# A change to a kernel

A Trainium2 kernel in Tile for eight cores. Each change is traced through the code before it is run; then its result is given, and at the end why.

## The reference

~~~python
import jax, jax.numpy as jnp
from jax import lax
import numpy as np
D_MODEL = 2048
BATCH = 1
SEQ = 256
DEPTH = 1
CHUNK = 64
N_LEFT_CHUNKS = 8
BAND = (N_LEFT_CHUNKS + 1) * CHUNK
ATT_WIDTH = D_MODEL // 2
ATT_HEADS = 8
ATT_HEAD_DIM = ATT_WIDTH // ATT_HEADS
MAX_REL = 128
REL_SIZE = 2 * MAX_REL + 1
GRN_WIDTH = D_MODEL - ATT_WIDTH
GRN_HEADS = 8
GRN_KEY_DIM = GRN_WIDTH // GRN_HEADS
GRN_VAL_DIM = GRN_WIDTH // GRN_HEADS
MIX_WIDTH = ATT_WIDTH + GRN_WIDTH
IN_COLS = 3 * ATT_WIDTH + 4 * GRN_WIDTH
D_FF = -(-8 * D_MODEL // (3 * 256)) * 256
EPS = 1e-6
kernel_name = "hybrid_chunk_attn_hgrn2_block"
def rmsnorm(x, gain):
    xf = x.astype(jnp.float32)
    y = xf * lax.rsqrt(jnp.mean(xf * xf, axis=-1, keepdims=True) + EPS)
    return (y * gain.astype(jnp.float32)).astype(x.dtype)
def chunk_band_attention(q, k, v, rel_bias):
    B, S, H, Dh = q.shape
    n_chunks = S // CHUNK
    qc = q.reshape(B, n_chunks, CHUNK, H, Dh)
    pad = ((0, 0), (N_LEFT_CHUNKS * CHUNK, 0), (0, 0), (0, 0))
    kp = jnp.pad(k, pad).reshape(B, n_chunks + N_LEFT_CHUNKS, CHUNK, H, Dh)
    vp = jnp.pad(v, pad).reshape(B, n_chunks + N_LEFT_CHUNKS, CHUNK, H, Dh)
    band_idx = jnp.arange(n_chunks)[:, None] + jnp.arange(N_LEFT_CHUNKS + 1)[None, :]
    kb = kp[:, band_idx].reshape(B, n_chunks, BAND, H, Dh)
    vb = vp[:, band_idx].reshape(B, n_chunks, BAND, H, Dh)
    scores = jnp.einsum('bcqhd,bckhd->bhcqk', qc, kb,
                        preferred_element_type=jnp.float32) * (Dh ** -0.5)
    dist = N_LEFT_CHUNKS * CHUNK + jnp.arange(CHUNK)[:, None] - jnp.arange(BAND)[None, :]
    rel_idx = jnp.clip(dist, -MAX_REL, MAX_REL) + MAX_REL
    bias = rel_bias.astype(jnp.float32)[:, rel_idx]
    scores = scores + bias[None, :, None]
    key_chunk = (jnp.arange(n_chunks)[:, None] - N_LEFT_CHUNKS
                 + jnp.arange(BAND)[None, :] // CHUNK)
    valid = key_chunk >= 0
    scores = jnp.where(valid[None, None, :, None, :], scores, jnp.finfo(jnp.float32).min)
    p = jax.nn.softmax(scores, axis=-1).astype(v.dtype)
    out = jnp.einsum('bhcqk,bckhd->bcqhd', p, vb)
    return out.reshape(B, S, H, Dh)
def hgrn2_mixer(q_raw, f_raw, i_val, g_raw, lb, gnorm_gain):
    B, S, _ = q_raw.shape
    n_chunks = S // CHUNK
    dtype = q_raw.dtype
    q = jax.nn.silu(q_raw.astype(jnp.float32))
    lbf = lb.astype(jnp.float32)
    f = lbf + (1.0 - lbf) * jax.nn.sigmoid(f_raw.astype(jnp.float32))
    k = 1.0 - f
    shp_k = (B, n_chunks, CHUNK, GRN_HEADS, GRN_KEY_DIM)
    q = q.reshape(shp_k)
    k = k.reshape(shp_k)
    b = jnp.cumsum(jnp.log(f).reshape(shp_k), axis=2)
    b_last = b[:, :, -1:]
    v = i_val.astype(jnp.float32).reshape(B, n_chunks, CHUNK, GRN_HEADS, GRN_VAL_DIM)
    q_dec = q * jnp.exp(b)
    a = jnp.einsum('bcthk,bcshk->bchts', q_dec, k * jnp.exp(-b))
    causal = jnp.tril(jnp.ones((CHUNK, CHUNK), dtype=bool))
    a = jnp.where(causal, a, 0.0)
    o_intra = jnp.einsum('bchts,bcshv->bcthv', a, v)
    u = jnp.einsum('bcshk,bcshv->bchkv', k * jnp.exp(b_last - b), v)
    decay = jnp.exp(b_last[:, :, 0])
    def step(state, inp):
        u_c, d_c = inp
        return d_c[..., None] * state + u_c, state
    s0 = jnp.zeros((B, GRN_HEADS, GRN_KEY_DIM, GRN_VAL_DIM), jnp.float32)
    _, s_start = lax.scan(step, s0, (jnp.swapaxes(u, 0, 1), jnp.swapaxes(decay, 0, 1)))
    s_start = jnp.swapaxes(s_start, 0, 1)
    o_inter = jnp.einsum('bcthk,bchkv->bcthv', q_dec, s_start)
    o = (o_intra + o_inter).reshape(B, S, GRN_HEADS, GRN_VAL_DIM)
    o = o * lax.rsqrt(jnp.mean(o * o, axis=-1, keepdims=True) + EPS) * gnorm_gain.astype(jnp.float32)
    o = o.reshape(B, S, GRN_HEADS * GRN_VAL_DIM) * jax.nn.silu(g_raw.astype(jnp.float32))
    return o.astype(dtype)
def setup_float32(seed: int = 0) -> dict:
    key = jax.random.key(0)
    ks = jax.random.split(key, 16)
    f32 = jnp.float32
    x = jax.random.normal(ks[0], (BATCH, SEQ, D_MODEL), f32)
    norm1_gain = 1.0 + 0.02 * jax.random.normal(ks[1], (DEPTH, D_MODEL), f32)
    w_in = jax.random.normal(ks[2], (DEPTH, D_MODEL, IN_COLS), f32) * D_MODEL ** -0.5
    rel_bias = 0.1 * jax.random.normal(ks[3], (DEPTH, ATT_HEADS, REL_SIZE), f32)
    lower_bounds = 0.1 * jax.random.normal(ks[4], (DEPTH + 1, GRN_WIDTH), f32)
    grn_norm_gain = 1.0 + 0.02 * jax.random.normal(ks[5], (DEPTH, GRN_VAL_DIM), f32)
    attn_out_gain = 1.0 + 0.02 * jax.random.normal(ks[6], (DEPTH, ATT_WIDTH), f32)
    w_out = jax.random.normal(ks[7], (DEPTH, MIX_WIDTH, D_MODEL), f32) * MIX_WIDTH ** -0.5
    norm2_gain = 1.0 + 0.02 * jax.random.normal(ks[8], (DEPTH, D_MODEL), f32)
    w_gate = jax.random.normal(ks[9], (DEPTH, D_MODEL, D_FF), f32) * D_MODEL ** -0.5
    w_up = jax.random.normal(ks[10], (DEPTH, D_MODEL, D_FF), f32) * D_MODEL ** -0.5
    w_down = jax.random.normal(ks[11], (DEPTH, D_FF, D_MODEL), f32) * D_FF ** -0.5
    final_gain = 1.0 + 0.02 * jax.random.normal(ks[12], (D_MODEL,), f32)
    return {"x": x, "norm1_gain": norm1_gain, "w_in": w_in, "rel_bias": rel_bias,
            "lower_bounds": lower_bounds, "grn_norm_gain": grn_norm_gain,
            "attn_out_gain": attn_out_gain, "w_out": w_out, "norm2_gain": norm2_gain,
            "w_gate": w_gate, "w_up": w_up, "w_down": w_down, "final_gain": final_gain}
def reference_float32(x, norm1_gain, w_in, rel_bias, lower_bounds, grn_norm_gain, attn_out_gain,
              w_out, norm2_gain, w_gate, w_up, w_down, final_gain):
    B, S, _ = x.shape
    lb_all = jnp.cumsum(jax.nn.softmax(lower_bounds.astype(jnp.float32), axis=0), axis=0)
    for l in range(DEPTH):
        h = rmsnorm(x, norm1_gain[l])
        proj = h @ w_in[l]
        o1 = ATT_WIDTH
        q_a = proj[..., 0:o1].reshape(B, S, ATT_HEADS, ATT_HEAD_DIM)
        k_a = proj[..., o1:2 * o1].reshape(B, S, ATT_HEADS, ATT_HEAD_DIM)
        v_a = proj[..., 2 * o1:3 * o1].reshape(B, S, ATT_HEADS, ATT_HEAD_DIM)
        base = 3 * ATT_WIDTH
        q_r = proj[..., base:base + GRN_WIDTH]
        f_r = proj[..., base + GRN_WIDTH:base + 2 * GRN_WIDTH]
        i_r = proj[..., base + 2 * GRN_WIDTH:base + 3 * GRN_WIDTH]
        g_r = proj[..., base + 3 * GRN_WIDTH:base + 4 * GRN_WIDTH]
        attn = chunk_band_attention(q_a, k_a, v_a, rel_bias[l]).reshape(B, S, ATT_WIDTH)
        attn = rmsnorm(attn, attn_out_gain[l])
        rec = hgrn2_mixer(q_r, f_r, i_r, g_r, lb_all[l], grn_norm_gain[l])
        mixed = jnp.concatenate([attn, rec.astype(attn.dtype)], axis=-1)
        x = x + (mixed @ w_out[l]).astype(x.dtype)
        h2 = rmsnorm(x, norm2_gain[l])
        ff = jax.nn.silu(h2 @ w_gate[l]) * (h2 @ w_up[l])
        x = x + (ff @ w_down[l]).astype(x.dtype)
    return rmsnorm(x, final_gain)
_drawn_inputs = setup_float32
def setup_float32(seed=0):
    import zlib
    import numpy as np
    out = dict(_drawn_inputs(seed))
    spreads = {}
    factors = {'lower_bounds': 8.0,
     'grn_norm_gain': 6.814,
     'attn_out_gain': 4.566,
     'norm2_gain': 4.718,
     'final_gain': 2.903}
    for name, (base, spread) in spreads.items():
        noise = np.random.default_rng([zlib.crc32(name.encode()), seed]).standard_normal(out[name].shape)
        drawn = base * np.exp(spread * noise) if base else spread * noise
        out[name] = __import__('jax').numpy.asarray(drawn.astype(out[name].dtype))
    for name, factor in factors.items():
        out[name] = (out[name] * factor).astype(out[name].dtype)
    return out
def setup_inputs():
    return {k: jnp.asarray(v).astype(jnp.bfloat16) for k, v in setup_float32(0).items()}
def reference(**inputs):
    out = reference_float32(**{k: v.astype(jnp.float32) for k, v in inputs.items()})
    return jax.tree.map(lambda v: v.astype(jnp.bfloat16), out)
~~~

## The kernel

This version passes the check below.

~~~python
import concourse.bass as bass
from concourse import mybir
BF = mybir.dt.bfloat16
F32 = mybir.dt.float32
U8 = mybir.dt.uint8
ACT = mybir.ActivationFunctionType
ALU = mybir.AluOpType
AXX = mybir.AxisListType.X
EPS = 1e-6
G8 = [list(range(8))]
A8 = ("core_a", "core_b", "hbm")
SCALE = 128 ** -0.5
def input_shard_spec():
    return {
        "rel_bias": (None, A8, None),
        "lower_bounds": (None, A8),
        "attn_out_gain": (None, A8),
        "w_out": (None, None, A8),
        "norm2_gain": (None, A8),
        "w_gate": (None, None, A8),
        "w_up": (None, None, A8),
        "w_down": (None, None, A8),
        "final_gain": (A8,),
    }
def kernel(tc, ins, outs):
    nc = tc.nc
    with tc.sbuf_pool(name="sb", bufs=1) as sb, tc.psum_pool(name="ps", bufs=8) as pp:
        _body(tc, nc, ins, outs, sb, pp)
def _body(tc, nc, ins, outs, sb, pp):
    def bank(dt=F32):
        return pp.tile([128, 512 if dt == F32 else 1024], dt, name="bank", tag="bank")
    def T(name, shape, dt=BF, tag=None):
        return sb.tile(shape, dt, name=name, **({"tag": tag} if tag else {}))
    V, A, P, PE, SP = nc.vector, nc.scalar, nc.gpsimd, nc.tensor, nc.sync
    A.preload_act_table_set("natural_log_exp_and_others")
    x = ins["x"][0]
    xs = T("xs", [128, 2, 2048])
    xsf = xs[:].rearrange("p h c -> p (h c)")
    xv = x.rearrange("(h p) c -> p h c", p=128)
    pid = SP.partition_id()
    par = pid % 2
    pr = pid // 2
    wv = ins["w_in"][0].rearrange("(k p) c -> p k c", p=128)
    winb = T("winb", [128, 3, 16, 256])
    win = [winb[:, r] for r in range(3)]
    wg_own = T("wgown", [128, 16, 128])
    tbase = [4096 - par * 1024, par * 1024, 5120 - par * 3072]
    qoff = [((pr + 3 - r) % 4) * 256 for r in range(3)]
    col = [SP.snap(tbase[r] + qoff[r]) for r in range(3)]
    gcol = SP.snap(pid * 128 + 6144)
    def load_win(r, k0, k1):
        SP.dma_start(out=win[r][:, k0:k1, :], in_=wv[:, k0:k1, bass.ds(col[r], 256)])
    for c in range(4):
        SP.dma_start(out=xs[:, :, c * 512:(c + 1) * 512], in_=xv[:, :, c * 512:(c + 1) * 512])
        load_win(0, 4 * c, 4 * c + 4)
    for r in (1, 2):
        for c in range(4):
            load_win(r, 4 * c, 4 * c + 4)
    xown_s = T("xown_s", [128, 2, 256])
    SP.dma_start(out=xown_s[:], in_=xv[:, :, bass.ds(SP.snap(pid * 256), 256)])
    for c in range(2):
        SP.dma_start(out=wg_own[:, 8 * c:8 * c + 8, :], in_=wv[:, 8 * c:8 * c + 8, bass.ds(gcol, 128)])
    wo = T("wo", [128, 16, 256])
    wov = ins["w_out"][0].rearrange("(k p) c -> p k c", p=128)
    for c in range(4):
        SP.dma_start(out=wo[:, 4 * c:4 * c + 4, :], in_=wov[:, 4 * c:4 * c + 4, :])
    wgu = T("wgu", [128, 16, 2, 704])
    gv = ins["w_gate"][0].rearrange("(k p) c -> p k c", p=128)
    uv = ins["w_up"][0].rearrange("(k p) c -> p k c", p=128)
    for c in range(8):
        SP.dma_start(out=wgu[:, 2 * c:2 * c + 2, 0, :], in_=gv[:, 2 * c:2 * c + 2, :])
        SP.dma_start(out=wgu[:, 2 * c:2 * c + 2, 1, :], in_=uv[:, 2 * c:2 * c + 2, :])
    wl = xsf[:, 0:2048].rearrange("p (k c) -> p k c", k=16)
    wd = winb[:].rearrange("p r k c -> p (r k c)").rearrange("p (r b c) -> p r b c", r=8, b=6)
    dv = ins["w_down"][0].rearrange("(r q) c -> r q c", q=704)
    g1 = T("g1", [128, 16])
    A.dma_start(out=g1[:], in_=ins["norm1_gain"][0].rearrange("(k p) -> p k", p=128))
    lbr = T("lbr", [128, 2])
    A.dma_start(out=lbr[:], in_=ins["lower_bounds"].rearrange("r p -> p r"))
    gn = T("gn", [128, 1])
    A.dma_start(out=gn[:], in_=ins["grn_norm_gain"].rearrange("o p -> p o"))
    ag = T("ag", [128, 1])
    A.dma_start(out=ag[:], in_=ins["attn_out_gain"].rearrange("o p -> p o"))
    g2 = T("g2", [128, 2])
    A.dma_start(out=g2[:], in_=ins["norm2_gain"][0].rearrange("(b p) -> p b", p=128))
    fg = T("fg", [128, 256])
    fgsrc = ins["final_gain"]
    A.dma_start(out=fg[:], in_=fgsrc[:].rearrange("(o c) -> o c", o=1).broadcast_to([128, 256]))
    rext = nc.dram_tensor("rext", [512], BF)
    rb = ins["rel_bias"][0]
    P.dma_start(out=rext[0:257].rearrange("(o c) -> o c", o=1), in_=rb[0:1, 0:257])
    P.dma_start(out=rext[257:512].rearrange("(c o) -> c o", o=1), in_=rb[0:1, 256:257].broadcast_to([255, 1]))
    hk = T("hk", [128, 2, 128])
    for b in range(2):
        src = rext[1 + 128 * b:1 + 128 * b + 128]
        hsrc = bass.AP(tensor=src.tensor, offset=src.offset, ap=[[1, 128], [1, 128]])
        P.dma_start(out=hk[:, b, :], in_=hsrc)
    identf = T("identf", [128, 128], F32)
    P.memset(identf[:], 0.0)
    P.affine_select(out=identf[:], in_=identf[:], compare_op=ALU.not_equal, fill=1.0, base=0,
                    pattern=[[-1, 128]], channel_multiplier=1)
    ident = T("ident", [128, 128])
    V.tensor_copy(ident[:], identf[:])
    anti = T("anti", [128, 128])
    P.memset(anti[:], 0.0)
    P.affine_select(out=anti[:], in_=anti[:], compare_op=ALU.not_equal, fill=128 ** 0.5, base=-127,
                    pattern=[[1, 128]], channel_multiplier=1)
    ones = T("ones", [128, 128])
    V.memset(ones[:], 1.0)
    ones8 = T("ones8", [8, 128], F32)
    V.memset(ones8[:], 1.0)
    mq = T("mq", [1, 128])
    V.memset(mq[:], 0.0)
    V.memset(mq[:, 0:64], 1.0)
    mk = T("mk", [1, 128])
    V.memset(mk[:], 0.0)
    V.memset(mk[:, 64:128], -1e30)
    cmf = T("cmf", [128, 128], F32)
    V.memset(cmf[:], 1.0)
    P.affine_select(out=cmf[:], in_=cmf[:], compare_op=ALU.is_ge, fill=0.0, base=0,
                    pattern=[[1, 128]], channel_multiplier=-1)
    cm = T("cm", [128, 128], U8)
    V.tensor_copy(cm[:], cmf[:])
    V.memset(cm[0:64, 64:128], 0)
    cmask = T("cmask", [128, 256], F32)
    V.memset(cmask[:], 1.0)
    for c in range(4):
        V.memset(cmask[:, 64 * c:64 * c + 1], 0.0)
    lbe = T("lbe", [128, 4], F32)
    V.tensor_tensor(lbe[:, 0:1], lbr[:, 1:2], lbr[:, 0:1], op=ALU.subtract)
    A.activation(lbe[:, 0:1], lbe[:, 0:1], ACT.Exp)
    V.tensor_scalar(lbe[:, 0:1], lbe[:, 0:1], 1.0, None, op0=ALU.add)
    V.reciprocal(lbe[:, 1:2], lbe[:, 0:1])
    V.tensor_scalar(lbe[:, 2:3], lbe[:, 1:2], -1.0, 1.0, op0=ALU.mult, op1=ALU.add)
    gnf = T("gnf", [128, 1], F32)
    V.tensor_copy(gnf[:], gn[:])
    agf = T("agf", [128, 1], F32)
    V.tensor_copy(agf[:], ag[:])
    epsb = T("epsb", [128, 1], F32)
    V.memset(epsb[:], EPS)
    def rsqrt_mean(out, in_, n, tmp):
        p = out.shape[0]
        A.activation(tmp, in_, ACT.Ln, bias=epsb[0:p, :], scale=1.0 / n)
        A.activation(out, tmp, ACT.Exp, scale=-0.5)
    xtb = T("xtb", [128, 2064], F32)
    xt = xtb[:, 0:2048].bitcast(BF).rearrange("p (k t) -> p k t", k=16)
    ss1 = T("ss1", [128, 2, 4], F32)
    junk = T("junk", [128, 512])
    for c in range(4):
        pt = bank(BF)
        ptv = pt[:].rearrange("p (k h t) -> p k h t", k=4, h=2)
        for k in range(4):
            for h in range(2):
                cc = (4 * c + k) * 128
                PE.transpose(ptv[:, k, h, :], xs[:, h, cc:cc + 128], ident[:])
        V.tensor_tensor(xt[:, 4 * c:4 * c + 4, :], pt[:].rearrange("p (k t) -> p k t", k=4),
                        g1[:, 4 * c:4 * c + 4].unsqueeze(2).broadcast_to([128, 4, 256]), op=ALU.mult)
        for h in range(2):
            A.activation(junk[:], xs[:, h, c * 512:(c + 1) * 512], ACT.Square, accum_out=ss1[:, h, c:c + 1])
    s1 = T("s1", [128, 2], F32)
    V.tensor_reduce(s1[:], ss1[:], axis=AXX, op=ALU.add)
    rs1 = T("rs1", [128, 2], F32)
    s1t = T("s1t", [128, 2], F32)
    rsqrt_mean(rs1[:], s1[:], 2048, s1t[:])
    rbp = bank()
    for h in range(2):
        PE.matmul(rbp[:, h * 128:(h + 1) * 128], lhsT=rs1[:, h:h + 1].broadcast_to([128, 128]),
                  rhs=identf[:], start=True, stop=True)
    rbc = T("rbc", [128, 256], F32)
    A.copy(rbc[:], rbp[:, 0:256])
    xo = T("xo", [128, 2, 2, 128], F32)
    vpid = V.partition_id()
    vpr = vpid // 2
    vq = [V.snap(((vpr + 3 - r) % 4) * 2) for r in range(3)]
    vp = [V.snap(((vpr + r + 1) % 4) * 2) for r in range(3)]
    sndb = T("sndb", [128, 3, 8, 256])
    rcvb = T("rcvb", [128, 3, 8, 256])
    snd = [sndb[:, r] for r in range(3)]
    rcv = [rcvb[:, r] for r in range(3)]
    loc = [T(f"loc{r}", [128, 2, 256]) for r in range(3)]
    for r in range(3):
        P.memset(snd[r], 0.0)
    mx = [T(f"mx{h}", [128, 2, 128]) for h in range(2)]
    mall = [T(f"mall{h}", [128, 8, 2, 128]) for h in range(2)]
    sa = [T(f"sa{h}", [1, 128], F32) for h in range(2)]
    saall = [T(f"saall{h}", [8, 128], F32) for h in range(2)]
    x2g = [T(f"x2g{h}", [128, 2, 128]) for h in range(2)]
    h2 = [T(f"h2{h}", [128, 8, 2, 128]) for h in range(2)]
    sx = [T(f"sx{h}", [1, 128], F32) for h in range(2)]
    sxall = [T(f"sxall{h}", [8, 128], F32) for h in range(2)]
    ff = [T(f"ff{h}", [128, 6, 128]) for h in range(2)]
    fall = [b[:].rearrange("p a b c -> p (a b c)")[:, 0:5120].rearrange("p (r b t) -> p r b t", r=8, b=5)
            for b in (sndb, rcvb)]
    fall5 = [wg_own[0:64, 8 * h:8 * h + 8, :] for h in range(2)]
    fin = [T(f"fin{h}", [128, 129], F32) for h in range(2)]
    finall = [xtb[:, 1032 * h:1032 * h + 1032].rearrange("p (r c) -> p r c", r=8) for h in range(2)]
    shared = [t[:] for t in [sndb, rcvb] + mall + saall + h2 + sxall + [wg_own, xtb]]
    with tc.collective(replica_groups=G8, shared_outs=shared, sems=17) as cc:
        sem = iter(cc.sems)
        def gather(dst, src, pattern="R p f -> S p R f", a2a=False):
            s = next(sem)
            kw = {"rearrange": pattern} if a2a else {"repeat": pattern}
            inc = cc.remote_dma_broadcast_einops(dst, src, remote_sem=s, **kw)
            cc.wait_inc(s, inc, acquire=[dst])
        for r in range(3):
            pj = bank()
            for b in range(2):
                for k in range(16):
                    PE.matmul(pj[:, b * 256:(b + 1) * 256], lhsT=win[r][:, k, b * 128:(b + 1) * 128],
                              rhs=xt[:, k, :], start=(k == 0), stop=(k == 15))
            V.tensor_tensor(snd[r][:, bass.ds(vq[r], 2), :], pj[:].rearrange("p (b t) -> p b t", b=2),
                            rbc[:].unsqueeze(1).broadcast_to([128, 2, 256]), op=ALU.mult)
            gather(rcv[r][:], snd[r][:], "R p S f -> S p R f", a2a=True)
        pxo = bank(BF)
        for h in range(2):
            for b in range(2):
                PE.transpose(pxo[:, (2 * h + b) * 128:(2 * h + b + 1) * 128],
                             xown_s[:, h, b * 128:(b + 1) * 128], ident[:])
        V.tensor_copy(xo[:].rearrange("p a b t -> p (a b t)"), pxo[:, 0:512])
        fq = T("fq", [128, 2, 256], F32)
        V.tensor_scalar(fq[:], rcv[0][:, bass.ds(vp[0], 2), :], -40.0, None, op0=ALU.max)
        def sigmoid(out, in_, tmp):
            A.activation(tmp, in_, ACT.Exp, scale=-1.0)
            A.activation(tmp, tmp, ACT.Ln, bias=1.0)
            A.activation(out, tmp, ACT.Exp, scale=-1.0)
        fs = T("fs", [128, 256], F32)
        tmp0 = T("tmp0", [128, 256], F32)
        sigmoid(fs[:], fq[:, 0, :], tmp0[:])
        ft = T("ft", [128, 256], F32)
        V.tensor_scalar(ft[:], fs[:], lbe[:, 2:3], lbe[:, 1:2], op0=ALU.mult, op1=ALU.add)
        kt = T("kt", [128, 256], F32)
        V.tensor_scalar(kt[:], ft[:], -1.0, 1.0, op0=ALU.mult, op1=ALU.add)
        lf = T("lf", [128, 256], F32)
        A.activation(lf[:], ft[:], ACT.Ln)
        bt = T("bt", [128, 256], F32)
        V.tensor_tensor_scan(bt[:], cmask[:], lf[:], 0.0, op0=ALU.mult, op1=ALU.add)
        qs = T("qs", [128, 256], F32)
        tmp1 = T("tmp1", [128, 256], F32)
        sigmoid(qs[:], fq[:, 1, :], tmp1[:])
        eb = T("eb", [128, 256], F32)
        A.activation(eb[:], bt[:], ACT.Exp)
        enb = T("enb", [128, 256], F32)
        A.activation(enb[:], bt[:], ACT.Exp, scale=-1.0)
        qf = T("qf", [128, 256], F32)
        V.tensor_tensor(qf[:], rcv[0][:, bass.ds(vp[0] + 1, 1), :].rearrange("p o t -> p (o t)"), qs[:], op=ALU.mult)
        qd = T("qd", [128, 256])
        V.tensor_tensor(qd[:], qf[:], eb[:], op=ALU.mult)
        kdf = T("kdf", [128, 256], F32)
        V.tensor_tensor(kdf[:], kt[:], enb[:], op=ALU.mult)
        kd = T("kd", [128, 256])
        A.copy(kd[:], kdf[:])
        kl = T("kl", [128, 256])
        ebl = eb[:].rearrange("p (c t) -> p c t", c=4)[:, :, 63:64]
        V.tensor_tensor(kl[:].rearrange("p (c t) -> p c t", c=4), kdf[:].rearrange("p (c t) -> p c t", c=4),
                        ebl.broadcast_to([128, 4, 64]), op=ALU.mult)
        klp = bank(BF)
        for h in range(2):
            PE.transpose(klp[:, h * 128:(h + 1) * 128], kl[:, h * 128:(h + 1) * 128], ident[:])
        klt = T("klt", [128, 2, 128])
        V.tensor_copy(klt[:].rearrange("p h k -> p (h k)"), klp[:, 0:256])
        at = T("at", [128, 2, 128])
        V.memset(at[:], 0.0)
        for h in range(2):
            ap_ = bank()
            PE.matmul(ap_[:, 0:128], lhsT=kd[:, h * 128:(h + 1) * 128], rhs=qd[:, h * 128:(h + 1) * 128],
                      start=True, stop=True)
            V.copy_predicated(at[:, h, :], cm[:], ap_[:, 0:128])
        V.tensor_copy(loc[1][:], rcv[1][:, bass.ds(vp[1], 2), :])
        qa, ka = loc[1][:, 0, :], loc[1][:, 1, :]
        pts = []
        for h in range(2):
            nk = 128 * (h + 1)
            sc = bank()
            for kb in range(h + 1):
                o = sc[:, kb * 128:(kb + 1) * 128]
                PE.matmul(o, lhsT=qa[:, h * 128:(h + 1) * 128], rhs=ka[:, kb * 128:(kb + 1) * 128],
                          start=True, stop=False)
                PE.matmul(o, lhsT=hk[:, h - kb, :], rhs=anti[:], start=False, stop=(kb != h))
                if kb == h:
                    PE.matmul(o, lhsT=mq[:], rhs=mk[:], start=False, stop=True)
            nm = T(f"nm{h}", [128, 1], F32)
            V.tensor_reduce(nm[:], sc[:, 0:nk], axis=AXX, op=ALU.max, negate=True)
            V.tensor_scalar(nm[:], nm[:], SCALE, None, op0=ALU.mult)
            pe_ = T(f"pe{h}", [128, nk], F32)
            rsum = T(f"rsum{h}", [128, 1], F32)
            A.activation(pe_[:], sc[:, 0:nk], ACT.Exp, bias=nm[:], scale=SCALE, accum_out=rsum[:])
            rinv = T(f"rinv{h}", [128, 1], F32)
            V.reciprocal(rinv[:], rsum[:])
            pb = T(f"pb{h}", [128, nk])
            V.tensor_scalar(pb[:], pe_[:], rinv[:], None, op0=ALU.mult)
            ptp = bank(BF)
            for kb in range(h + 1):
                PE.transpose(ptp[:, kb * 128:(kb + 1) * 128], pb[:, kb * 128:(kb + 1) * 128], ident[:])
            pt_ = T(f"pt{h}", [128, nk])
            A.copy(pt_[:], ptp[:, 0:nk])
            pts.append(pt_)
        gp = bank()
        for k in range(16):
            PE.matmul(gp[:, 0:256], lhsT=wg_own[:, k, :], rhs=xt[:, k, :], start=(k == 0), stop=(k == 15))
        gr = T("gr", [128, 256], F32)
        V.tensor_tensor(gr[:], gp[:, 0:256], rbc[:], op=ALU.mult)
        gc = T("gc", [128, 256], F32)
        V.tensor_scalar(gc[:], gr[:], -40.0, None, op0=ALU.max)
        gsg = T("gsg", [128, 256], F32)
        tmp2 = T("tmp2", [128, 256], F32)
        sigmoid(gsg[:], gc[:], tmp2[:])
        sg = T("sg", [128, 256], F32)
        V.scalar_tensor_tensor(sg[:], in0=gr[:], scalar=gnf[:], in1=gsg[:], op0=ALU.mult, op1=ALU.mult)
        for r in range(8):
            SP.dma_start(out=wd[:, r, 0:5, :], in_=dv[r, 0:640, :].rearrange("(b p) c -> p b c", p=128))
        SP.dma_start(out=wd[0:64, :, 5, :], in_=dv[:, 640:704, :].rearrange("r p c -> p r c"))
        V.tensor_copy(loc[2][:], rcv[2][:, bass.ds(vp[2], 2), :])
        vtp = bank(BF)
        for i in range(2):
            for h in range(2):
                PE.transpose(vtp[:, (2 * i + h) * 128:(2 * i + h + 1) * 128],
                             loc[2][:, i, h * 128:(h + 1) * 128], ident[:])
        vt = T("vt", [128, 2, 2, 128])
        V.tensor_copy(vt[:].rearrange("p a b c -> p (a b c)"), vtp[:, 0:512])
        vi, va = vt[:, 0], vt[:, 1]
        sts = [None]
        stf = None
        for c in range(3):
            up = bank()
            lo = 64 * (c % 2)
            PE.matmul(up[:, 0:128], lhsT=klt[lo:lo + 64, c // 2, :], rhs=vi[lo:lo + 64, c // 2, :],
                      start=True, stop=True)
            sb_ = T(f"stb{c}", [128, 128])
            if c == 0:
                nstf = T(f"stf{c}", [128, 128], F32)
                V.tensor_copy(nstf[:], up[:, 0:128])
            else:
                nstf = T(f"stf{c}", [128, 128], F32)
                V.scalar_tensor_tensor(nstf[:], in0=stf[:], scalar=eb[:, 64 * c + 63:64 * c + 64],
                                       in1=up[:, 0:128], op0=ALU.mult, op1=ALU.add)
            A.copy(sb_[:], nstf[:])
            stf = nstf
            sts.append(sb_)
        for h in range(2):
            oa = bank()
            for kb in range(h + 1):
                PE.matmul(oa[:, 0:128], lhsT=va[:, kb, :], rhs=pts[h][:, kb * 128:(kb + 1) * 128],
                          start=(kb == 0), stop=(kb == h))
            A.activation(mx[h][:, 0, :], oa[:, 0:128], ACT.Copy, scale=agf[:])
            sqa = T(f"sqa{h}", [128, 128])
            A.activation(sqa[:], oa[:, 0:128], ACT.Square)
            og = bank()
            PE.matmul(og[:, 0:128], lhsT=vi[:, h, :], rhs=at[:, h, :], start=True, stop=False)
            if h == 0:
                PE.matmul(og[:, 64:128], lhsT=sts[1][:], rhs=qd[:, 64:128], start=False, stop=True)
            else:
                PE.matmul(og[:, 0:64], lhsT=sts[2][:], rhs=qd[:, 128:192], start=False, stop=False)
                PE.matmul(og[:, 64:128], lhsT=sts[3][:], rhs=qd[:, 192:256], start=False, stop=True)
            sqo = T(f"sqo{h}", [128, 128])
            A.activation(sqo[:], og[:, 0:128], ACT.Square)
            sso = bank()
            PE.matmul(sso[:, 0:128], lhsT=ones[:], rhs=sqo[:], start=True, stop=True)
            osg = T(f"osg{h}", [128, 128], F32)
            V.tensor_tensor(osg[:], og[:, 0:128], sg[:, h * 128:(h + 1) * 128], op=ALU.mult)
            rso = T(f"rso{h}", [128, 128], F32)
            rst = T(f"rst{h}", [128, 128], F32)
            rsqrt_mean(rso[:], sso[:, 0:128], 128, rst[:])
            V.tensor_tensor(mx[h][:, 1, :], osg[:], rso[:], op=ALU.mult)
            gather(mall[h][:].rearrange("p r a t -> p r (a t)"), mx[h][:].rearrange("p a t -> p (a t)"))
            ssa = bank()
            PE.matmul(ssa[0:1, 0:128], lhsT=ones[:, 0:1], rhs=sqa[:], start=True, stop=True)
            V.tensor_copy(sa[h][:], ssa[0:1, 0:128])
            gather(saall[h][:], sa[h][:], "R p f -> S (R p) f")
        x2b = []
        for h in range(2):
            yo = bank()
            yv = yo[:].rearrange("p (s b t) -> p s b t", s=2, b=2)
            for s in (1, 0):
                for b in range(2):
                    for r in range(8):
                        PE.matmul(yv[:, s, b, :], lhsT=wo[:, 8 * s + r, b * 128:(b + 1) * 128],
                                  rhs=mall[h][:, r, s, :], start=(r == 0), stop=(r == 7))
            rp = bank()
            PE.matmul(rp[:, 0:128], lhsT=ones8[:], rhs=saall[h][:], start=True, stop=True)
            ra = T(f"ra{h}", [128, 128], F32)
            rat = T(f"rat{h}", [128, 128], F32)
            rsqrt_mean(ra[:], rp[:, 0:128], 1024, rat[:])
            rr = T(f"rr{h}", [128, 2, 128], F32, tag="rr")
            V.tensor_tensor(rr[:], yv[:, 1], xo[:, h], op=ALU.add)
            ta = T(f"ta{h}", [128, 2, 128], F32, tag="ta")
            V.tensor_tensor(ta[:], yv[:, 0], ra[:].unsqueeze(1).broadcast_to([128, 2, 128]), op=ALU.mult)
            x2 = T(f"x2{h}", [128, 2, 128])
            V.tensor_tensor(x2[:], ta[:], rr[:], op=ALU.add)
            V.tensor_tensor(x2g[h][:], x2[:], g2[:].unsqueeze(2).broadcast_to([128, 2, 128]), op=ALU.mult)
            gather(h2[h][:].rearrange("p r a t -> p r (a t)"), x2g[h][:].rearrange("p a t -> p (a t)"))
            sqx = T(f"sqx{h}", [128, 2, 128])
            A.activation(sqx[:], x2[:], ACT.Square)
            ssx = bank()
            for b in range(2):
                PE.matmul(ssx[0:1, 0:128], lhsT=ones[:, 0:1], rhs=sqx[:, b, :], start=(b == 0), stop=(b == 1))
            V.tensor_copy(sx[h][:], ssx[0:1, 0:128])
            gather(sxall[h][:], sx[h][:], "R p f -> S (R p) f")
            x2b.append(x2)
        r2s = []
        for h in range(2):
            rp = bank()
            PE.matmul(rp[:, 0:128], lhsT=ones8[:], rhs=sxall[h][:], start=True, stop=True)
            r2 = T(f"r2{h}", [128, 128], F32)
            r2t = T(f"r2t{h}", [128, 128], F32)
            rsqrt_mean(r2[:], rp[:, 0:128], 2048, r2t[:])
            r2s.append(r2)
        for h in range(2):
            r2 = r2s[h]
            bk = [bank(), bank(), bank()]
            def blk(i):
                return bk[i // 4][:, (i % 4) * 128:(i % 4 + 1) * 128]
            if h == 0:
                for c in range(8):
                    V.tensor_copy(wl[:, 2 * c:2 * c + 2, :].rearrange("p k (s f) -> p k s f", s=2),
                                  wgu[:, 2 * c:2 * c + 2, :, 640:704])
            for k in range(16):
                rhs = h2[h][:, k // 2, k % 2, :]
                lw = [wgu[:, k, 0, 128 * i:128 * i + 128] for i in range(4)]
                lw += [wgu[:, k, 1, 128 * i:128 * i + 128] for i in range(4)]
                lw += [wgu[:, k, 0, 512:640], wgu[:, k, 1, 512:640], wl[:, k, :]]
                for i in range(11):
                    PE.matmul(blk(i), lhsT=lw[i], rhs=rhs, start=(k == 0 and i % 4 == 0), stop=(k == 15), skip_group_check=True)
            for part, (n, gsl, usl, np_, f0) in enumerate((
                    (4, bk[0][:, 0:512], bk[1][:, 0:512], 128, 0),
                    (1, blk(8), blk(9), 128, 4),
                    (1, bk[2][0:64, 256:384], bk[2][64:128, 256:384], 64, 5))):
                rb_ = r2[0:np_, :].unsqueeze(1).broadcast_to([np_, n, 128])
                gs = xsf[0:np_, 2048:2048 + 256 * n].bitcast(F32).rearrange("p (n t) -> p n t", n=n)
                V.tensor_tensor(gs, gsl.rearrange("p (n t) -> p n t", n=n), rb_, op=ALU.mult)
                sl = T(f"sl{h}{part}", [np_, n, 128], F32, tag=f"sl{part}")
                A.activation(sl[:], gs, ACT.Silu)
                us = xsf[0:np_, 3072:3072 + 256 * n].bitcast(F32).rearrange("p (n t) -> p n t", n=n)
                V.tensor_tensor(us, usl.rearrange("p (n t) -> p n t", n=n), rb_, op=ALU.mult)
                V.tensor_tensor(ff[h][0:np_, f0:f0 + n, :], us, sl[:], op=ALU.mult)
            gather(fall[h][:].rearrange("p r a t -> p r (a t)"), ff[h][:, 0:5, :].rearrange("p a t -> p (a t)"))
            gather(fall5[h][:], ff[h][0:64, 5, :])
        for h in range(2):
            yd = bank()
            o = yd[:, 0:256]
            for b in range(2):
                PE.matmul(yd[:, b * 128:(b + 1) * 128], lhsT=x2b[h][:, b, :], rhs=ident[:], start=(b == 0), stop=False,
                          skip_group_check=True)
            for r in range(8):
                for b in range(5):
                    PE.matmul(o, lhsT=fall[h][:, r, b, :], rhs=wd[:, r, b, :], start=False, stop=False,
                              skip_group_check=True)
            for r in range(8):
                PE.matmul(o, lhsT=fall5[h][:, r, :], rhs=wd[0:64, r, 5, :], start=False, stop=(r == 7),
                          skip_group_check=True)
            jk = T(f"jk{h}", [128, 256], F32, tag="jk")
            A.activation(jk[:], o, ACT.Square, accum_out=fin[h][:, 128:129])
            V.tensor_tensor(fin[h][:, 0:128].bitcast(BF), o, fg[:], op=ALU.mult)
            gather(finall[h][:], fin[h][:])
            sf = T(f"sf{h}", [128, 1], F32)
            V.tensor_reduce(sf[:], finall[h][:, :, 128:129].rearrange("p r o -> p (r o)"),
                            axis=AXX, op=ALU.add)
            rf = T(f"rf{h}", [128, 1], F32)
            rft = T(f"rft{h}", [128, 1], F32)
            rsqrt_mean(rf[:], sf[:], 2048, rft[:])
            yo_ = xs[:, h, :].rearrange("p (r c) -> p r c", r=8)
            V.tensor_scalar(yo_, finall[h][:, :, 0:128].bitcast(BF), rf[:], None, op0=ALU.mult)
            SP.dma_start(out=outs[0][0, h * 128:(h + 1) * 128, :], in_=xs[:, h, :])
~~~

## The check

Each version is built for the chip and then run in the instruction-level simulator with its race detector on. The run must end, and the outputs must be finite and agree with the reference within bounds. A version can fail by a data race, a semaphore race, a deadlock, NaN or inf, wrong values, a read of memory that it has not written, or a refusal by the build. The simulator fills memory that was never written with NaN and refuses most reads of bytes that still belong to an earlier tile. Tile gives a tile its slot at its first write; tiles of one tag take their slots in the order in which the code first writes them, while other ready work may be reordered; a deadlock over slots is found when the kernel is built.

## Change 1, to the kernel above

~~~diff
--- before.py
+++ after.py
@@ -48,33 +48,43 @@
     qoff = [((pr + 3 - r) % 4) * 256 for r in range(3)]
     col = [SP.snap(tbase[r] + qoff[r]) for r in range(3)]
     gcol = SP.snap(pid * 128 + 6144)
-    def load_win(r, k0, k1):
-        SP.dma_start(out=win[r][:, k0:k1, :], in_=wv[:, k0:k1, bass.ds(col[r], 256)])
+    inflight = []
+    def load(out, in_, depth=4, after=()):
+        ins_ = SP.dma_start(out=out, in_=in_).ins
+        deps = list(after)
+        if len(inflight) >= depth:
+            deps.append(inflight[-depth])
+        for d in deps:
+            tc.add_manual_dep(ins_, d.name, mybir.DependencyInfo(mybir.DependencyClass.Sync,
+                                                                 mybir.DependencyReason.DATA), reason="load pacing")
+        inflight.append(ins_)
+        return ins_
+    def load_win(r, k0, k1, **kw):
+        load(win[r][:, k0:k1, :], wv[:, k0:k1, bass.ds(col[r], 256)], **kw)
     for c in range(4):
-        SP.dma_start(out=xs[:, :, c * 512:(c + 1) * 512], in_=xv[:, :, c * 512:(c + 1) * 512])
-        load_win(0, 4 * c, 4 * c + 4)
-    for r in (1, 2):
+        load(xs[:, :, c * 512:(c + 1) * 512], xv[:, :, c * 512:(c + 1) * 512], depth=8)
+    for r in range(3):
         for c in range(4):
             load_win(r, 4 * c, 4 * c + 4)
     xown_s = T("xown_s", [128, 2, 256])
-    SP.dma_start(out=xown_s[:], in_=xv[:, :, bass.ds(SP.snap(pid * 256), 256)])
-    for c in range(2):
-        SP.dma_start(out=wg_own[:, 8 * c:8 * c + 8, :], in_=wv[:, 8 * c:8 * c + 8, bass.ds(gcol, 128)])
+    load(xown_s[:], xv[:, :, bass.ds(SP.snap(pid * 256), 256)])
+    for c in range(4):
+        load(wg_own[:, 4 * c:4 * c + 4, :], wv[:, 4 * c:4 * c + 4, bass.ds(gcol, 128)])
     wo = T("wo", [128, 16, 256])
     wov = ins["w_out"][0].rearrange("(k p) c -> p k c", p=128)
-    for c in range(4):
-        SP.dma_start(out=wo[:, 4 * c:4 * c + 4, :], in_=wov[:, 4 * c:4 * c + 4, :])
+    for c in (2, 3, 0, 1):
+        load(wo[:, 4 * c:4 * c + 4, :], wov[:, 4 * c:4 * c + 4, :])
     wgu = T("wgu", [128, 16, 2, 704])
     gv = ins["w_gate"][0].rearrange("(k p) c -> p k c", p=128)
     uv = ins["w_up"][0].rearrange("(k p) c -> p k c", p=128)
     for c in range(8):
-        SP.dma_start(out=wgu[:, 2 * c:2 * c + 2, 0, :], in_=gv[:, 2 * c:2 * c + 2, :])
-        SP.dma_start(out=wgu[:, 2 * c:2 * c + 2, 1, :], in_=uv[:, 2 * c:2 * c + 2, :])
+        load(wgu[:, 2 * c:2 * c + 2, 0, :], gv[:, 2 * c:2 * c + 2, :])
+        load(wgu[:, 2 * c:2 * c + 2, 1, :], uv[:, 2 * c:2 * c + 2, :])
     wl = xsf[:, 0:2048].rearrange("p (k c) -> p k c", k=16)
     wd = winb[:].rearrange("p r k c -> p (r k c)").rearrange("p (r b c) -> p r b c", r=8, b=6)
     dv = ins["w_down"][0].rearrange("(r q) c -> r q c", q=704)
-    g1 = T("g1", [128, 16])
-    A.dma_start(out=g1[:], in_=ins["norm1_gain"][0].rearrange("(k p) -> p k", p=128))
+    g1r = T("g1r", [16, 128])
+    A.dma_start(out=g1r[:], in_=ins["norm1_gain"][0].rearrange("(k p) -> k p", p=128))
     lbr = T("lbr", [128, 2])
     A.dma_start(out=lbr[:], in_=ins["lower_bounds"].rearrange("r p -> p r"))
     gn = T("gn", [128, 1])
@@ -142,10 +152,14 @@
         p = out.shape[0]
         A.activation(tmp, in_, ACT.Ln, bias=epsb[0:p, :], scale=1.0 / n)
         A.activation(out, tmp, ACT.Exp, scale=-0.5)
-    xtb = T("xtb", [128, 2064], F32)
-    xt = xtb[:, 0:2048].bitcast(BF).rearrange("p (k t) -> p k t", k=16)
+    xt = T("xt", [128, 16, 256])
+    g1p = bank(BF)
+    PE.transpose(g1p[:, 0:16], g1r[:], ident[0:16, 0:16])
+    g1 = T("g1", [128, 16], F32)
+    V.tensor_copy(g1[:], g1p[:, 0:16])
     ss1 = T("ss1", [128, 2, 4], F32)
-    junk = T("junk", [128, 512])
+    xo = T("xo", [128, 2, 2, 128], F32)
+    junk = xo[:, 0].rearrange("p b t -> p (b t)").bitcast(BF)
     for c in range(4):
         pt = bank(BF)
         ptv = pt[:].rearrange("p (k h t) -> p k h t", k=4, h=2)
@@ -156,30 +170,23 @@
         V.tensor_tensor(xt[:, 4 * c:4 * c + 4, :], pt[:].rearrange("p (k t) -> p k t", k=4),
                         g1[:, 4 * c:4 * c + 4].unsqueeze(2).broadcast_to([128, 4, 256]), op=ALU.mult)
         for h in range(2):
-            A.activation(junk[:], xs[:, h, c * 512:(c + 1) * 512], ACT.Square, accum_out=ss1[:, h, c:c + 1])
+            A.activation(junk, xs[:, h, c * 512:(c + 1) * 512], ACT.Square, accum_out=ss1[:, h, c:c + 1])
     s1 = T("s1", [128, 2], F32)
     V.tensor_reduce(s1[:], ss1[:], axis=AXX, op=ALU.add)
     rs1 = T("rs1", [128, 2], F32)
     s1t = T("s1t", [128, 2], F32)
     rsqrt_mean(rs1[:], s1[:], 2048, s1t[:])
-    rbp = bank()
-    for h in range(2):
-        PE.matmul(rbp[:, h * 128:(h + 1) * 128], lhsT=rs1[:, h:h + 1].broadcast_to([128, 128]),
-                  rhs=identf[:], start=True, stop=True)
-    rbc = T("rbc", [128, 256], F32)
-    A.copy(rbc[:], rbp[:, 0:256])
-    xo = T("xo", [128, 2, 2, 128], F32)
     vpid = V.partition_id()
     vpr = vpid // 2
     vq = [V.snap(((vpr + 3 - r) % 4) * 2) for r in range(3)]
     vp = [V.snap(((vpr + r + 1) % 4) * 2) for r in range(3)]
     sndb = T("sndb", [128, 3, 8, 256])
-    rcvb = T("rcvb", [128, 3, 8, 256])
+    rcvb = T("rcvb", [128, 3072], F32)
     snd = [sndb[:, r] for r in range(3)]
-    rcv = [rcvb[:, r] for r in range(3)]
+    rcv = [rcvb[:, 1024 * r:1024 * r + 1024].bitcast(BF).rearrange("p (s t) -> p s t", s=8) for r in range(3)]
     loc = [T(f"loc{r}", [128, 2, 256]) for r in range(3)]
     for r in range(3):
-        P.memset(snd[r], 0.0)
+        (V, P, P)[r].memset(snd[r].rearrange("p s t -> p (s t)").bitcast(F32), 0.0)
     mx = [T(f"mx{h}", [128, 2, 128]) for h in range(2)]
     mall = [T(f"mall{h}", [128, 8, 2, 128]) for h in range(2)]
     sa = [T(f"sa{h}", [1, 128], F32) for h in range(2)]
@@ -188,13 +195,16 @@
     h2 = [T(f"h2{h}", [128, 8, 2, 128]) for h in range(2)]
     sx = [T(f"sx{h}", [1, 128], F32) for h in range(2)]
     sxall = [T(f"sxall{h}", [8, 128], F32) for h in range(2)]
-    ff = [T(f"ff{h}", [128, 6, 128]) for h in range(2)]
-    fall = [b[:].rearrange("p a b c -> p (a b c)")[:, 0:5120].rearrange("p (r b t) -> p r b t", r=8, b=5)
-            for b in (sndb, rcvb)]
-    fall5 = [wg_own[0:64, 8 * h:8 * h + 8, :] for h in range(2)]
+    sndf = sndb[:].rearrange("p r s t -> p (r s t)")
+    ff = [sndf[:, 768 * h:768 * h + 768].rearrange("p (n t) -> p n t", n=6) for h in range(2)]
+    gsb, slb, usb = [sndf[:, 1536 * i:1536 * i + 1536].bitcast(F32).rearrange("p (n t) -> p n t", n=6)
+                     for i in (1, 2, 3)]
+    fall = [T(f"fall{h}", [128, 8, 5, 128]) for h in range(2)]
+    fall5 = [mall[0][0:64, 4 * h:4 * h + 4].rearrange("p r s t -> p (r s t)").rearrange("p (r t) -> p r t", r=8)
+             for h in range(2)]
     fin = [T(f"fin{h}", [128, 129], F32) for h in range(2)]
-    finall = [xtb[:, 1032 * h:1032 * h + 1032].rearrange("p (r c) -> p r c", r=8) for h in range(2)]
-    shared = [t[:] for t in [sndb, rcvb] + mall + saall + h2 + sxall + [wg_own, xtb]]
+    finall = [rcvb[:, 1032 * h:1032 * h + 1032].rearrange("p (r c) -> p r c", r=8) for h in range(2)]
+    shared = [t[:] for t in [rcvb] + mall + saall + h2 + sxall + fall]
     with tc.collective(replica_groups=G8, shared_outs=shared, sems=17) as cc:
         sem = iter(cc.sems)
         def gather(dst, src, pattern="R p f -> S p R f", a2a=False):
@@ -208,9 +218,16 @@
                 for k in range(16):
                     PE.matmul(pj[:, b * 256:(b + 1) * 256], lhsT=win[r][:, k, b * 128:(b + 1) * 128],
                               rhs=xt[:, k, :], start=(k == 0), stop=(k == 15))
+            if r == 0:
+                rbp = bank()
+                for h in range(2):
+                    PE.matmul(rbp[:, h * 128:(h + 1) * 128], lhsT=rs1[:, h:h + 1].broadcast_to([128, 128]),
+                              rhs=identf[:], start=True, stop=True)
+                rbc = T("rbc", [128, 256], F32)
+                A.copy(rbc[:], rbp[:, 0:256])
             V.tensor_tensor(snd[r][:, bass.ds(vq[r], 2), :], pj[:].rearrange("p (b t) -> p b t", b=2),
                             rbc[:].unsqueeze(1).broadcast_to([128, 2, 256]), op=ALU.mult)
-            gather(rcv[r][:], snd[r][:], "R p S f -> S p R f", a2a=True)
+            gather(rcv[r], snd[r], "R p S f -> S p R f", a2a=True)
         pxo = bank(BF)
         for h in range(2):
             for b in range(2):
@@ -219,39 +236,37 @@
         V.tensor_copy(xo[:].rearrange("p a b t -> p (a b t)"), pxo[:, 0:512])
         fq = T("fq", [128, 2, 256], F32)
         V.tensor_scalar(fq[:], rcv[0][:, bass.ds(vp[0], 2), :], -40.0, None, op0=ALU.max)
-        def sigmoid(out, in_, tmp):
-            A.activation(tmp, in_, ACT.Exp, scale=-1.0)
-            A.activation(tmp, tmp, ACT.Ln, bias=1.0)
-            A.activation(out, tmp, ACT.Exp, scale=-1.0)
-        fs = T("fs", [128, 256], F32)
-        tmp0 = T("tmp0", [128, 256], F32)
-        sigmoid(fs[:], fq[:, 0, :], tmp0[:])
-        ft = T("ft", [128, 256], F32)
-        V.tensor_scalar(ft[:], fs[:], lbe[:, 2:3], lbe[:, 1:2], op0=ALU.mult, op1=ALU.add)
-        kt = T("kt", [128, 256], F32)
-        V.tensor_scalar(kt[:], ft[:], -1.0, 1.0, op0=ALU.mult, op1=ALU.add)
-        lf = T("lf", [128, 256], F32)
-        A.activation(lf[:], ft[:], ACT.Ln)
+        def sigmoid(out, in_):
+            A.activation(out, in_, ACT.Exp, scale=-1.0)
+            A.activation(out, out, ACT.Ln, bias=1.0)
+            A.activation(out, out, ACT.Exp, scale=-1.0)
+        fs = xsf[:, 0:512].bitcast(F32)
+        sigmoid(fs, fq[:, 0, :])
+        ft = xsf[:, 512:1024].bitcast(F32)
+        V.tensor_scalar(ft, fs, lbe[:, 2:3], lbe[:, 1:2], op0=ALU.mult, op1=ALU.add)
+        kt = xsf[:, 1024:1536].bitcast(F32)
+        V.tensor_scalar(kt, ft, -1.0, 1.0, op0=ALU.mult, op1=ALU.add)
+        lf = xsf[:, 1536:2048].bitcast(F32)
+        A.activation(lf, ft, ACT.Ln)
         bt = T("bt", [128, 256], F32)
-        V.tensor_tensor_scan(bt[:], cmask[:], lf[:], 0.0, op0=ALU.mult, op1=ALU.add)
-        qs = T("qs", [128, 256], F32)
-        tmp1 = T("tmp1", [128, 256], F32)
-        sigmoid(qs[:], fq[:, 1, :], tmp1[:])
+        V.tensor_tensor_scan(bt[:], cmask[:], lf, 0.0, op0=ALU.mult, op1=ALU.add)
+        qs = xsf[:, 2048:2560].bitcast(F32)
+        sigmoid(qs, fq[:, 1, :])
         eb = T("eb", [128, 256], F32)
         A.activation(eb[:], bt[:], ACT.Exp)
-        enb = T("enb", [128, 256], F32)
-        A.activation(enb[:], bt[:], ACT.Exp, scale=-1.0)
-        qf = T("qf", [128, 256], F32)
-        V.tensor_tensor(qf[:], rcv[0][:, bass.ds(vp[0] + 1, 1), :].rearrange("p o t -> p (o t)"), qs[:], op=ALU.mult)
+        enb = xsf[:, 2560:3072].bitcast(F32)
+        A.activation(enb, bt[:], ACT.Exp, scale=-1.0)
+        qf = xsf[:, 3072:3584].bitcast(F32)
+        V.tensor_tensor(qf, rcv[0][:, bass.ds(vp[0] + 1, 1), :].rearrange("p o t -> p (o t)"), qs, op=ALU.mult)
         qd = T("qd", [128, 256])
-        V.tensor_tensor(qd[:], qf[:], eb[:], op=ALU.mult)
-        kdf = T("kdf", [128, 256], F32)
-        V.tensor_tensor(kdf[:], kt[:], enb[:], op=ALU.mult)
+        V.tensor_tensor(qd[:], qf, eb[:], op=ALU.mult)
+        kdf = xsf[:, 3584:4096].bitcast(F32)
+        V.tensor_tensor(kdf, kt, enb, op=ALU.mult)
         kd = T("kd", [128, 256])
-        A.copy(kd[:], kdf[:])
+        A.copy(kd[:], kdf)
         kl = T("kl", [128, 256])
         ebl = eb[:].rearrange("p (c t) -> p c t", c=4)[:, :, 63:64]
-        V.tensor_tensor(kl[:].rearrange("p (c t) -> p c t", c=4), kdf[:].rearrange("p (c t) -> p c t", c=4),
+        V.tensor_tensor(kl[:].rearrange("p (c t) -> p c t", c=4), kdf.rearrange("p (c t) -> p c t", c=4),
                         ebl.broadcast_to([128, 4, 64]), op=ALU.mult)
         klp = bank(BF)
         for h in range(2):
@@ -267,7 +282,7 @@
             V.copy_predicated(at[:, h, :], cm[:], ap_[:, 0:128])
         V.tensor_copy(loc[1][:], rcv[1][:, bass.ds(vp[1], 2), :])
         qa, ka = loc[1][:, 0, :], loc[1][:, 1, :]
-        pts = []
+        pts, pbs = [], []
         for h in range(2):
             nk = 128 * (h + 1)
             sc = bank()
@@ -288,12 +303,7 @@
             V.reciprocal(rinv[:], rsum[:])
             pb = T(f"pb{h}", [128, nk])
             V.tensor_scalar(pb[:], pe_[:], rinv[:], None, op0=ALU.mult)
-            ptp = bank(BF)
-            for kb in range(h + 1):
-                PE.transpose(ptp[:, kb * 128:(kb + 1) * 128], pb[:, kb * 128:(kb + 1) * 128], ident[:])
-            pt_ = T(f"pt{h}", [128, nk])
-            A.copy(pt_[:], ptp[:, 0:nk])
-            pts.append(pt_)
+            pbs.append(pb)
         gp = bank()
         for k in range(16):
             PE.matmul(gp[:, 0:256], lhsT=wg_own[:, k, :], rhs=xt[:, k, :], start=(k == 0), stop=(k == 15))
@@ -302,13 +312,21 @@
         gc = T("gc", [128, 256], F32)
         V.tensor_scalar(gc[:], gr[:], -40.0, None, op0=ALU.max)
         gsg = T("gsg", [128, 256], F32)
-        tmp2 = T("tmp2", [128, 256], F32)
-        sigmoid(gsg[:], gc[:], tmp2[:])
+        sigmoid(gsg[:], gc[:])
         sg = T("sg", [128, 256], F32)
         V.scalar_tensor_tensor(sg[:], in0=gr[:], scalar=gnf[:], in1=gsg[:], op0=ALU.mult, op1=ALU.mult)
         for r in range(8):
-            SP.dma_start(out=wd[:, r, 0:5, :], in_=dv[r, 0:640, :].rearrange("(b p) c -> p b c", p=128))
-        SP.dma_start(out=wd[0:64, :, 5, :], in_=dv[:, 640:704, :].rearrange("r p c -> p r c"))
+            load(wd[:, r, 0:5, :], dv[r, 0:640, :].rearrange("(b p) c -> p b c", p=128))
+        load(wd[0:64, :, 5, :], dv[:, 640:704, :].rearrange("r p c -> p r c"))
+        for h in range(2):
+            pb = pbs[h]
+            nk = 128 * (h + 1)
+            ptp = bank(BF)
+            for kb in range(h + 1):
+                PE.transpose(ptp[:, kb * 128:(kb + 1) * 128], pb[:, kb * 128:(kb + 1) * 128], ident[:])
+            pt_ = T(f"pt{h}", [128, nk])
+            A.copy(pt_[:], ptp[:, 0:nk])
+            pts.append(pt_)
         V.tensor_copy(loc[2][:], rcv[2][:, bass.ds(vp[2], 2), :])
         vtp = bank(BF)
         for i in range(2):
@@ -425,15 +443,13 @@
                     (1, blk(8), blk(9), 128, 4),
                     (1, bk[2][0:64, 256:384], bk[2][64:128, 256:384], 64, 5))):
                 rb_ = r2[0:np_, :].unsqueeze(1).broadcast_to([np_, n, 128])
-                gs = xsf[0:np_, 2048:2048 + 256 * n].bitcast(F32).rearrange("p (n t) -> p n t", n=n)
+                gs, sl, us = [t_[0:np_, f0:f0 + n, :] for t_ in (gsb, slb, usb)]
                 V.tensor_tensor(gs, gsl.rearrange("p (n t) -> p n t", n=n), rb_, op=ALU.mult)
-                sl = T(f"sl{h}{part}", [np_, n, 128], F32, tag=f"sl{part}")
-                A.activation(sl[:], gs, ACT.Silu)
-                us = xsf[0:np_, 3072:3072 + 256 * n].bitcast(F32).rearrange("p (n t) -> p n t", n=n)
+                A.activation(sl, gs, ACT.Silu)
                 V.tensor_tensor(us, usl.rearrange("p (n t) -> p n t", n=n), rb_, op=ALU.mult)
-                V.tensor_tensor(ff[h][0:np_, f0:f0 + n, :], us, sl[:], op=ALU.mult)
+                V.tensor_tensor(ff[h][0:np_, f0:f0 + n, :], us, sl, op=ALU.mult)
             gather(fall[h][:].rearrange("p r a t -> p r (a t)"), ff[h][:, 0:5, :].rearrange("p a t -> p (a t)"))
-            gather(fall5[h][:], ff[h][0:64, 5, :])
+            gather(fall5[h], ff[h][0:64, 5, :])
         for h in range(2):
             yd = bank()
             o = yd[:, 0:256]
@@ -450,7 +466,7 @@
             jk = T(f"jk{h}", [128, 256], F32, tag="jk")
             A.activation(jk[:], o, ACT.Square, accum_out=fin[h][:, 128:129])
             V.tensor_tensor(fin[h][:, 0:128].bitcast(BF), o, fg[:], op=ALU.mult)
-            gather(finall[h][:], fin[h][:])
+            gather(finall[h], fin[h][:])
             sf = T(f"sf{h}", [128, 1], F32)
             V.tensor_reduce(sf[:], finall[h][:, :, 128:129].rearrange("p r o -> p (r o)"),
                             axis=AXX, op=ALU.add)
~~~

### Trace

1. Hunks in order.
 - SP loads go through `load`, which adds a manual Sync edge to the fourth load back. `wg_own` loads in four pieces, and the `wo` pieces are reordered.
 - `g1` becomes a load of `g1r` [16,128], a PE transpose into bank `g1p`, and an F32 copy.
 - `xt` gets its own tile, and `junk` is a bf16 view of `xo[:, 0]`.
 - The `rbp`/`rbc` block moves into the r == 0 trip of the projection loop.
 - `rcvb` becomes F32 [128,3072], with `rcv[r]` as bf16 views. The memsets use F32 views, with r = 0 on V.
 - `ff`, `gsb`, `slb` and `usb` live in `sndb`. `fall` gets its own tiles, `fall5` lies in `mall[0]`, and `finall` lies in `rcvb`. The shared list follows.
 - The HGRN temporaries move into `xsf`, and `sigmoid` works in place.
 - The `ptp`/`pt_` block moves after the gate and after the wd loads.
 - The FF temporaries are slices of `gsb`, `slb` and `usb`.

2. Pacing. Loads 0-3 (xs) use depth=8, and the list is shorter than 8, so no edge is added. Load 4 (win r=0, c=0) appends `inflight[-4]`, which is load 0; load 5 takes load 1. Every target was appended earlier, since `inflight.append(ins_)` comes last. Could the edge point the wrong way and make a cycle? The call passes the later instruction first and the earlier one's name second, as `issue_after` describes an edge to the earlier instruction from the later. The wd loads wait on earlier loads and on the PE's reads of `win`; neither waits on a later SP load. No cycle appears.

3. `g1`. `PE.transpose(g1p[:, 0:16], g1r[:], ident[0:16, 0:16])` contracts over 16 partitions and gives [128,16] in bf16, matching `bank(BF)`. The Trainium skill's PSUM page says a 2-byte transpose writes word pairs. Here there are 16 elements at unit step from a word boundary, so each lands at its own address. `ident` is written above by `V.tensor_copy(ident[:], identf[:])`. `g1` column k is gain[k*128+p], as before. The multiply has one PSUM input and one SBUF input, which is legal.

4. `junk` is 256 F32, or 512 bf16, matching the 512 columns of Square. It is only a discard output. `xo` is fully written by V from `pxo` before its read in `rr`. It holds no stale or unwritten bytes.

5. `rbc`. On trip r=0 the PE does 32 matmuls into `pj`, then `rbp`; A copies `rbc`; then V reads both. Trips 1 and 2 use the same `rbc`. The gate's `gr` reads it later under the same name. Bank order is g1p, four pt, pj, rbp, pj, pj. The ninth must wait for g1p, which V's copy frees without needing any later bank. In the moved attention block the order is sc0, sc1, gp, ptp, ptp, vtp. Each sc is freed by the max and Exp and gp by `gr`, none of which needs `ptp`. No slot cycle exists.

6. `rcv`. Each r covers F32 1024r..1024r+1024, which is 2048 bf16, or 8 x 256. The dynamic slices `rcv[0][:, bass.ds(vp[0], 2), :]` now act on a bitcast view; in bf16 elements the step is 256 as before. How the builder scales the offset is unprinted, but it is an ordinary view. Nothing printed contradicts it.

7. `sndb`. The total is 3*8*256 = 6144 bf16. `ff` takes 0..1536; the three scratch views take 1536..3072, 3072..4608 and 4608..6144, each 768 F32 = 6 x 128. Part slices f0 = 0, 4, 5 with n = 4, 1, 1 fit. Is the all-to-all still reading `snd` when V writes here? V's `gs` needs h2 data from every core, and each sender had already received all three rcv pieces in order to compute `mx`, then `x2g`. So the sends have landed. Between h=0 and h=1 the scratch is rewritten, but by tracked local A and V accesses, and `ff[1]` is disjoint from `ff[0]`, whose send may still be running.

8. `fall5` in `mall[0]`. The slice [64,4,2,128] becomes [64,8,128]: h=0 takes rows 0-3 and h=1 rows 4-7. Can a peer write it while this core's PE still reads `mall[0][:, r, s, :]`? The peer's `ff[0]` needs `h2[0]` for k = 0..15, so all eight cores' `x2g[0]`. This core's `x2g[0]` follows `rr` and `ta`, which use `yv[:, 1]` and `yv[:, 0]`, and those finish all 32 matmuls over `mall[0]`. The receive semaphore carries that order to the peer. `fall5[1]` follows the same chain, with more behind it. This closes by causality.

9. `finall` in `rcvb`. F32 0..2064 overlaps rcv[0], rcv[1] and the first 16 words of rcv[2]. A peer sends `fin[0]` after its `yd`, which needs this core's `ff[0]`. That comes after this core's `mx[0]`, which needs `qd` (rcv[0]), `loc[1]` (rcv[1]) and `vt` from `loc[2]` (rcv[2]). All reads are done. The halves 0..1032 and 1032..2064 are disjoint. `finall` is written in full, 8 x 129, by the gather.

10. `xsf`. Eight 512-wide bf16 slices fill 0..4096 without overlap. Old readers of `xs` are the transposes and Squares, local and tracked. `wl` (0..2048) is written at FF h=0, after fs..lf are consumed; the final `yo_` comes later still. In `sigmoid`, three A passes in place feed each other, with dependencies tracked on that range. `fs` feeds `ft`, `ft` feeds `kt` and `lf`; no slice is overwritten before use.

11. Space, per partition with 32-byte rounding.
 - Weights and x: 91136. Small loads, masks and constants: 5504, giving 96640.
 - xt, g1, sums, xo: 10432, giving 107072. sndb and rcvb: 24576, giving 131648. loc: 3072.
 - mx to sxall: 22528. fall: 20480. fin: 1088. Running total 178816.
 - rbc, fq, bt, eb: 5120. qd to at: 2560. Attention: 3264. Gate: 4096. vt: 1024. States: 2304. Running total 197184.
 - Mixer outputs: 4096. Out projection: 6144. r2: 2048. jk and sums: 1216. Total 210688.

 The Trainium skill's SBUF page gives about 208 KiB, 212992 bytes. It fits by about 2,100, with growth of about 2272 over the passing version.

12. The shared list covers every remote destination: rcvb (rcv, finall), mall (including fall5), saall, h2, sxall, fall. `sndb` and `wg_own` no longer receive remote writes. Gathers number 3 + 4 + 4 + 4 + 2 = 17, equal to `sems=17`.

13. Weighing. No certain fault was found. The riskiest new access is the remote write of `fall5` over `mall[0]`, closed by `rhs = h2[h][:, k // 2, k % 2, :]`, which makes every sender wait for all cores' `x2g`. Residual doubt lies in the narrow space margin and in dynamic slicing and remote addressing of the bitcast `rcv`. The forecast is a pass.

Verdict before the run: it passes the check (chance of passing: 80 in 100).

### Result

The version passed the check.

## Why change 1 passed

A near version gave wrong values:

~~~text
AssertionError: relative error 1.370511e+00 > 2e-2
assert 1.3705108830971247 < 0.02
~~~

From that version to this one:

~~~diff
--- before.py
+++ after.py
@@ -159,5 +159,6 @@
     V.tensor_copy(g1[:], g1p[:, 0:16])
     ss1 = T("ss1", [128, 2, 4], F32)
-    junk = wgu[:, 15, 1, 0:512]
+    xo = T("xo", [128, 2, 2, 128], F32)
+    junk = xo[:, 0].rearrange("p b t -> p (b t)").bitcast(BF)
     for c in range(4):
         pt = bank(BF)
@@ -176,5 +177,4 @@
     s1t = T("s1t", [128, 2], F32)
     rsqrt_mean(rs1[:], s1[:], 2048, s1t[:])
-    xo = T("xo", [128, 2, 2, 128], F32)
     vpid = V.partition_id()
     vpr = vpid // 2
~~~

The easiest place to break was the scratch output of the eight Square passes, two in each of the four trips. `A.activation(junk, xs[:, h, c * 512:(c + 1) * 512], ACT.Square, accum_out=ss1[:, h, c:c + 1])` needs only `ss1`, yet it really writes 512 bf16 values to `junk`.

In the passing version `junk = xo[:, 0].rearrange("p b t -> p (b t)").bitcast(BF)` covers 256 F32 of `xo`. `xo` carries nothing yet. Later `V.tensor_copy(xo[:].rearrange("p a b t -> p (a b t)"), pxo[:, 0:512])` rewrites all 512 F32, and only then does `V.tensor_tensor(rr[:], yv[:, 1], xo[:, h], op=ALU.add)` read it.

The near version had `junk = wgu[:, 15, 1, 0:512]`. Those bytes are w_up weights for k = 15, columns 0 to 511. Their load, `load(wgu[:, 2 * c:2 * c + 2, 1, :], ...)` with c = 7, stands earlier in the code, so the dependency tracking puts the Squares after it. No later load restores the bytes. The FF matmuls through `lw += [wgu[:, k, 1, 128 * i:128 * i + 128] for i in range(4)]` then read squares of x as weights. That yields finite, ordered, wrong numbers: relative error 1.370511 against 2e-2, with no race reported. The rule comes from the code: a discard output is a real write, ordered by program order.

On a chip. No chip run of this version is shown, and a pass in the simulator leaves that open.

The trace in hindsight. Step 4 decided it: `xo` is rewritten in full before `rr` reads it. Steps 7 to 9 close the remote reuse by data dependence. Step 5's count holds: the order g1p, four pt, pj, rbp, pj, pj makes the last pj the ninth bank. Step 11's mixer line holds too: `sqa` and `sqo` take 256 bytes each and `osg`, `rso`, `rst` 512 each, which is 2048 per h and 4096 in all. Step 6 rested on unprinted builder scaling of a bitcast slice. The pass settles the narrow space margin, and that doubt for the simulator only.

To carry over. When a discarded output is moved into another tile's bytes, check that this tile's real contents are written after the discard and before their first read; a tile already loaded by an earlier line is destroyed without any race being reported.
